# A change to a kernel

A Trainium2 kernel in raw Bass. Each change is traced through the code before it is run; then its result is given, and at the end why.

## The inputs

From the reference program:

~~~python
D_MODEL = 1024
BATCH = 1
SEQ = 1024
DEPTH = 1
DEC_BATCH = 8
DEC_SEQ = 4
PAST_LEN = 4096
PAGE_SIZE = 128
N_HEADS = 8
HEAD_DIM = 64
D_ATTN = N_HEADS * HEAD_DIM
Q_BLOCK = 128
FORGET_BIAS_MIN = 2.0
FORGET_BIAS_MAX = 12.0
D_GMLP = D_MODEL // 2
GMLP_GROUPS = 4
GMLP_GROUP_DIM = D_GMLP // GMLP_GROUPS
CHUNK = 128
N_GROUPS = 4
EXPERTS_PER_GROUP = 4
N_EXPERTS = N_GROUPS * EXPERTS_PER_GROUP
TOP_K = 2
D_EXPERT = D_MODEL // 4
ALPHA = (2.0 * DEPTH) ** 0.25
BETA = (8.0 * DEPTH) ** -0.25
LN_EPS = 1e-5
ADA_SCALE = 0.2
SPLIT_SIZES = (D_ATTN, D_ATTN, D_ATTN, N_HEADS, D_GMLP, D_GMLP, D_MODEL, D_MODEL)
SPLIT_POINTS = tuple(int(s) for s in np.cumsum(SPLIT_SIZES)[:-1])
D_IN = int(sum(SPLIT_SIZES))
kernel_name = 'fox_gmlp_hmoe_deepnorm_adaln_step'
~~~

The reference program's inputs, by name, type and shape:

~~~text
x_prompt: float32 [1, 1024, 1024]
x_sample: float32 [8, 4, 1024]
c_prompt: float32 [1, 1024]
c_sample: float32 [8, 1024]
cache_k: float32 [1, 320, 128, 8, 64]
cache_v: float32 [1, 320, 128, 8, 64]
cache_logf: float32 [1, 320, 128, 8]
page_table: int32 [8, 32]
w_ada: float32 [1, 1024, 6144]
b_ada: float32 [1, 6144]
w_in: float32 [1, 1024, 4616]
b_f: float32 [1, 8]
gmlp_ln_g: float32 [1, 512]
gmlp_ln_b: float32 [1, 512]
w_s: float32 [1, 4, 128, 128]
b_s: float32 [1, 4, 128]
w_attn_out: float32 [1, 512, 1024]
w_gmlp_out: float32 [1, 512, 1024]
w_o: float32 [1, 1024, 1024]
ln1_g: float32 [1, 1024]
ln1_b: float32 [1, 1024]
w_group_router: float32 [1, 1024, 4]
b_group_router: float32 [1, 4]
w_expert_router: float32 [1, 1024, 16]
b_expert_router: float32 [1, 16]
w_exp_gate: float32 [1, 16, 1024, 256]
w_exp_up: float32 [1, 16, 1024, 256]
w_exp_down: float32 [1, 16, 256, 1024]
ln2_g: float32 [1, 1024]
ln2_b: float32 [1, 1024]
~~~

## The kernel

This version passes the check below. Parts that the changes do not touch are left out, as marked.

~~~python
from contextlib import ExitStack
import numpy as np
import concourse.bass as bass
from concourse import mybir
F32 = mybir.dt.float32
I32 = mybir.dt.int32
ALU = mybir.AluOpType
ACT = mybir.ActivationFunctionType
AX = mybir.AxisListType
P = 128
D = 1024
KD = D // P
SEQ = 1024
DEC_B, DEC_S = 8, 4
NS = DEC_B * DEC_S
T = SEQ + NS
PT = SEQ // P
NT = PT + 1
BLK = T // 3
# ... lines 20 to 24 left out
NB = 1 + DEC_B
# ... lines 26 to 30 left out
COL_GG = COL_GA + D
# ... lines 32 to 36 left out
TILE_ROWS = [P] * PT + [NS]
# ... lines 38 to 40 left out
        self.eng, self.sem, self.base, self.n = eng, sem, 0, 0
# ... lines 42 to 46 left out
        self.before, self.per = self.base + self.n, per
# ... lines 48 to 51 left out
class Mem:
    def __init__(self, nc, ctx, tag):
        self.nc, self.ctx, self.tag, self.taken = nc, ctx, tag, []
        ctx.callback(self.release)
    def sb(self, name, shape, dt=F32):
        return self.ctx.enter_context(self.nc.sbuf_tensor(f"{self.tag}_{name}", shape, dt))
    def sem(self, name):
        self.taken.append(self.nc.alloc_semaphore(f"{self.tag}_{name}"))
        return self.taken[-1]
    def sems(self, name, n):
        return [self.sem(f"{name}{i}") for i in range(n)]
    def start(self, sems):
        for sem in sems:
            self.nc.gpsimd.sem_inc(sem, START)
        self.nc.all_engine_barrier()
    def release(self):
        if self.taken:
            self.nc.clear_and_free_semaphores(self.taken)
            self.nc.all_engine_barrier()
def modulate(nc, io, g, ps):
    with ExitStack() as ctx:
        m = Mem(nc, ctx, "mod")
        c_sb, cs = m.sb("c", [NB, D]), m.sb("cs", [NB, D])
        csT = m.sb("csT", [P, KD, NB])
        b_bc = m.sb("b_bc", [NB, 6 * D])
        ada = m.sb("ada", [NB, 6, D])
        ada_out = m.sem("ada_out")
        w = [g.arena[:, KD * T:KD * T + KD * D].rearrange("p (k n) -> p k n", k=KD), m.sb("w1", [P, KD, D])]
        x_sb, xs_sb = m.sb("x", [P, PT, D]), m.sb("xs", [NS, D])
        modT = m.sb("modT", [P, 2, KD, NB])
        hs = m.sb("hs", [P, KD, NS])
# ... lines 83 to 86 left out
        w_in = m.sems("w_in", 2)
# ... lines 88 to 95 left out
        with nc.Block() as block:
            @block.sync
            def _(sp):
                sp.dma_start(c_sb[0:1, :], io["c_prompt"]).then_inc(c_in, 16)
                sp.dma_start(c_sb[1:NB, :], io["c_sample"]).then_inc(c_in, 16)
                sp.dma_start(b_bc[:], io["b_ada"].partition_broadcast(NB).rearrange("p a n -> p (a n)")).then_inc(bias_in, 16)
                with sp.Fori(0, 3) as it:
                    for s in range(2):
                        sp.wait_ge(ada_mm[s], START + it)
                        sp.dma_start(w[s][:, :, :], w_v[:, :, bass.ds((2 * it + s) * D, D)]).then_inc(w_in[s], 16)
                for s in range(2):
                    sp.wait_ge(ada_copied[s], START + 3)
                sp.dma_start(g.ada_rows, ada[:]).then_inc(ada_out, 16)
# ... lines 109 to 127 left out
            def _(act):
# ... lines 129 to 131 left out
                for k in range(0, KD, 2):
                    for half in range(2):
                        b = 2 * ((k // 2) % 2) + half
                        act.wait_ge(xT_done[b], k // 4 + 1)
                        nc.scalar.activation(g.hT[:, k, half * 512:half * 512 + 512], ps[:, b, :], ACT.Identity,
                                             scale=modT[:, 1, k, 0:1], bias=modT[:, 0, k, 0:1]).then_inc(hT_done[b], 1)
            @block.tensor
            def _(pe):
                pe.wait_ge(silu_done, 1)
                pe.wait_ge(consts, 1)
                for k in range(KD):
                    last = nc.tensor.transpose(ps[:, 0, 16 * k:16 * k + NB], cs[:, k * P:k * P + P], g.ident[0:NB, 0:NB])
                last.then_inc(cT_done, 1)
                pe.wait_ge(cT_copied, 1)
                with pe.Fori(0, 3) as it:
                    for s in range(2):
                        pe.wait_ge(w_in[s], 16 * it + 16)
                        pe.wait_ge(ada_copied[s], START + it)
                        for k in range(KD):
                            for j in range(4):
                                last = nc.tensor.matmul(ps[32 * j:32 * j + NB, 1 + s, 0:256], csT[:, k, :],
# ... lines 153 to 157 left out
                for r in range(2):
                    for k in range(KD):
                        last = nc.tensor.transpose(ps[:, 3, 16 * (KD * r + k):16 * (KD * r + k) + NB],
                                                   ada[:, r, k * P:k * P + P], g.ident[0:NB, 0:NB])
# ... lines 162 to 176 left out
                for k in range(KD):
                    last = nc.tensor.transpose(ps[:, 0, NS * k:NS * k + NS], xs_sb[:, k * P:k * P + P],
                                               g.ident[0:NS, 0:NS])
                last.then_inc(xsT_done, 1)
            @block.vector
            def _(dve):
                link = Chain(dve, own)
                dve.wait_ge(cT_done, 1)
                nc.vector.tensor_copy(csT[:], ps[:, 0, 0:16 * KD].rearrange("p (k n) -> p k n", n=16)[:, :, 0:NB])\
                    .then_inc(cT_copied, 1)
                dve.wait_ge(bias_in, 16)
                with dve.Fori(0, 3) as it:
                    for s in range(2):
                        dve.wait_ge(ada_mm[s], START + it + 1)
                        for j in range(4):
                            last = nc.vector.tensor_tensor(
                                ada[:, bass.ds(2 * it + s, 1), 256 * j:256 * j + 256].rearrange("p a n -> p (a n)"),
                                ps[32 * j:32 * j + NB, 1 + s, 0:256],
                                b_bc[:, bass.ds((2 * it + s) * D + 256 * j, 256)], ALU.add)
                        last.then_inc(ada_copied[s], 1)
                dve.wait_ge(modT_done, 1)
                mT = ps[:, 3, 0:32 * KD].rearrange("p (r k n) -> p r k n", r=2, n=16)
                nc.vector.tensor_copy(modT[:, 0], mT[:, 0, :, 0:NB]).then_inc(modT_copied, 1)
                nc.vector.tensor_scalar(modT[:, 1], mT[:, 1, :, 0:NB], 1.0, None, ALU.add).then_inc(modT_copied, 1)
# ... lines 201 to 210 left out
                per_seq = [modT[:, r, :, 1:NB].unsqueeze(3).to_broadcast([P, KD, DEC_B, DEC_S]) for r in range(2)]
                link(nc.vector.tensor_tensor(hs[:].rearrange(seqs, s=DEC_S),
                                             ps[:, 0, 0:NS * KD].rearrange("p (k b s) -> p k b s", k=KD, s=DEC_S),
                                             per_seq[1], ALU.mult))
                link(nc.vector.tensor_tensor(g.hT[:, :, SEQ:T].rearrange(seqs, s=DEC_S),
                                             hs[:].rearrange(seqs, s=DEC_S), per_seq[0], ALU.add))
def project_in(nc, io, g, ps):
    with ExitStack() as ctx:
        m = Mem(nc, ctx, "pin")
# ... lines 220 to 222 left out
        f_x, f_e, f_u, f_l = (m.sb(n, [H, T]) for n in ("f_x", "f_e", "f_u", "f_l"))
        f_one = m.sb("f_one", [H, SEQ])
        logfT, ncumT, logf = m.sb("logfT", [H, T]), m.sb("ncumT", [H, T]), m.sb("logf", [P, NT, H])
        w_in, w_used = m.sems("w_in", 2), m.sems("w_used", 2)
# ... lines 227 to 233 left out
        w_v = io["w_in"][0].rearrange("(k p) n -> p k n", p=P)
# ... lines 235 to 237 left out
        with nc.Block() as block:
            @block.sync
            def _(sp):
# ... lines 241 to 243 left out
                with sp.Fori(0, 2) as it:
                    for s, (at, by) in enumerate(((COL_Q, COL_V - COL_Q), (COL_K, COL_GV - COL_K))):
                        sp.wait_ge(w_used[s], START + it)
                        sp.dma_start(w[s][:], w_v[:, :, bass.ds(it * by + at, 512)]).then_inc(w_in[s], 16)
# ... lines 248 to 250 left out
            def _(pe):
# ... lines 252 to 257 left out
                with pe.Fori(0, 2) as it:
                    for s in range(2):
                        pe.wait_ge(w_in[s], 16 * it + 16)
                        for t in range(NT):
                            n = s * NT + t
                            b, use, rows = n % 6, n // 6, TILE_ROWS[t]
# ... lines 264 to 280 left out
                for r, src in enumerate((logfT, ncumT)):
                    for t in range(NT):
                        rows = TILE_ROWS[t]
# ... lines 284 to 286 left out
            def evacuate(eng, copy, parity):
                with eng.Fori(0, 2) as it:
                    for n in range(GROUPS):
                        b, use, s, t = n % 6, n // 6, n // NT, n % NT
                        if b % 2 == parity:
# ... lines 292 to 294 left out
                            copy(g.z[0:TILE_ROWS[t], bass.ds(it, 1), s, t, :].rearrange("p a n -> p (a n)"),
                                 ps[0:TILE_ROWS[t], b, :]).then_inc(free[b], 1)
            @block.vector
            def _(dve):
# ... lines 299 to 321 left out
                cs = ncumT[:, SEQ:T].rearrange("h (b s) -> h b s", s=DEC_S)
                xs = f_x[:, SEQ:T].rearrange("h (b s) -> h b s", s=DEC_S)
                link(nc.vector.tensor_copy(cs[:, :, 0], xs[:, :, 0]))
                for s in range(1, DEC_S):
                    last = nc.vector.tensor_tensor(cs[:, :, s], cs[:, :, s - 1], xs[:, :, s], ALU.add)
                    if s < DEC_S - 1:
# ... lines 328 to 330 left out
                nc.vector.tensor_copy(g.ncum_new[:], ncumT[:, SEQ:T])
                dve.wait_ge(fT_done, 1)
                for r, dst in enumerate((logf, g.ncum)):
                    nc.vector.tensor_copy(dst[:, 0:PT, :], ps[:, 7, r * NT * H:(r * NT + PT) * H]
                                          .rearrange("p (t h) -> p t h", h=H)).then_inc(f_abs, 1)
                    nc.vector.tensor_copy(dst[0:NS, PT, :], ps[0:NS, 7, (r * NT + PT) * H:(r + 1) * NT * H])\
                        .then_inc(f_abs, 1)
            @block.scalar
            def _(act):
                evacuate(act, nc.scalar.copy, 1)
                act.wait_ge(f_abs, 1)
                nc.scalar.activation(f_e[:], f_l[:], ACT.Exp, scale=-1.0).then_inc(f_exp, 1)
# ... lines 343 to 350 left out
            def _(pool):
# ... lines 352 to 354 left out
                for dst, dst_s, src in ((io["new_k_prompt"], io["new_k_sample"], g.z[:, 0, 1]),
# ... lines 356 to 358 left out
                    pool.dma_start(dst_s[0].rearrange("b s h d -> (b s) (h d)"), src[0:NS, PT, :]).then_inc(out, 16)
                pool.wait_ge(f_abs, 6)
                with nc.allow_non_contiguous_dma(reason="eight columns"):
                    pool.dma_start(io["new_logf_prompt"][0, 0].rearrange(tok, p=P), logf[:, 0:PT, :]).then_inc(out, 16)
                    pool.dma_start(io["new_logf_sample"][0].rearrange("b s h -> (b s) h"), logf[0:NS, PT, :])\
                        .then_inc(out, 16)
                pool.wait_ge(out, 6 * 16)
def gmlp(nc, io, g, ps):
    with ExitStack() as ctx:
        m = Mem(nc, ctx, "gm")
        ws, wsT = m.sb("ws", [P, NGRP, P]), m.sb("wsT", [P, NGRP, P])
        ws_new = m.sb("ws_new", [NS, NGRP, NS])
# ... lines 371 to 382 left out
        with nc.Block() as block:
            @block.sync
            def _(sp):
                sp.dma_start(ws[:], io["w_s"][0].rearrange("g t s -> t g s")).then_inc(loaded, 16)
                sp.dma_start(bs[:].rearrange("p g t -> p (g t)"),
                             io["b_s"].rearrange("a g t -> a (g t)").partition_broadcast(P)
                             .rearrange("p a n -> p (a n)")).then_inc(loaded, 16)
                sp.dma_start(ln_g[:], io["gmlp_ln_g"].partition_broadcast(P).rearrange("p a n -> p (a n)")).then_inc(loaded, 16)
                sp.dma_start(ln_b[:], io["gmlp_ln_b"].partition_broadcast(P).rearrange("p a n -> p (a n)")).then_inc(loaded, 16)
                sp.wait_ge(cleared, 1)
                with nc.allow_non_contiguous_dma(reason="4x4 corners of w_s, transposed"):
                    for b in range(DEC_B):
                        at = slice(b * DEC_S, (b + 1) * DEC_S)
                        for grp in range(NGRP):
                            sp.dma_start(ws_new[at, grp, at],
                                         io["w_s"][0, grp, 0:DEC_S, 0:DEC_S].rearrange("t s -> s t")).then_inc(new_in, 16)
                sp.wait_ge(q_scaled, 1)
                sp.dma_start(g.q_rows, g.z[0:NS, 0, 0, PT, :]).then_inc(out, 16)
                sp.wait_ge(normed, NT)
                sp.dma_start(io["new_gmlp_v_sample"][0].rearrange("b s n -> (b s) n"), gv[0:NS, PT, :]).then_inc(out, 16)
                sp.wait_ge(out, 32)
            @block.gpsimd
            def _(pool):
# ... lines 406 to 411 left out
                nc.gpsimd.tensor_scalar(g.z[0:NS, 0, 0, PT, :], g.z[0:NS, 0, 0, PT, :], HD ** -0.5, None, ALU.mult)\
                    .then_inc(q_scaled, 1)
            @block.scalar
            def _(act):
                for t in range(NT):
                    at = gv[0:TILE_ROWS[t], t, :]
# ... lines 418 to 421 left out
            def _(pe):
# ... lines 423 to 427 left out
                for t in range(NT):
                    rows, b = TILE_ROWS[t], t % 2
# ... lines 430 to 436 left out
            def _(dve):
# ... lines 438 to 440 left out
                nc.vector.tensor_tensor(wsT[:], ps[:, 0, :].rearrange("p (g t) -> p g t", g=NGRP),
                                        upto[:].unsqueeze(1).to_broadcast([P, NGRP, P]), ALU.mult).then_inc(wsT_ready, 1)
                dve.wait_ge(new_in, 16 * DEC_B * NGRP)
                nc.vector.tensor_tensor(ws_new[:], ws_new[:], upto[0:NS, 0:NS].unsqueeze(1)
                                        .to_broadcast([NS, NGRP, NS]), ALU.mult).then_inc(wsT_ready, 1)
                for t in range(NT):
                    rows = TILE_ROWS[t]
# ... lines 448 to 450 left out
                for t in range(NT):
                    rows = TILE_ROWS[t]
# ... lines 453 to 459 left out
                def norm(t):
                    rows = TILE_ROWS[t]
# ... lines 462 to 466 left out
                def gate(t):
# ... lines 468 to 474 left out
                    else:
                        u = g.uT[:, :, SEQ:T]
                        spt = sp_b[b][:, :, 0:NS]
                        split = "p g (b s) -> p g b s"
                        nc.vector.tensor_tensor(spt.rearrange(split, s=DEC_S),
                                                ps[:, 1 + b, 0:NGRP * NS].rearrange("p (g b s) -> p g b s", g=NGRP, s=DEC_S),
                                                bs[:, :, 0:DEC_S].unsqueeze(2).to_broadcast([P, NGRP, DEC_B, DEC_S]),
# ... lines 482 to 489 left out
def attend_prompt(nc, io, g, ps):
# ... lines 491 to 495 left out
    for hh in range(2):
        for which in range(2):
            for half in range(2):
                groups.append(("qk", hh, which, half))
# ... lines 500 to 506 left out
    with ExitStack() as ctx:
        m = Mem(nc, ctx, "pat")
# ... lines 509 to 527 left out
        with nc.Block() as block:
# ... lines 529 to 554 left out
            def _(pe):
                pe.wait_ge(one_set, 2)
                with pe.Fori(0, H // 2) as it:
                    def group(n):
# ... lines 559 to 561 left out
                        if what == "qk":
                            hh, which, half = at
                            for i in range(4):
                                last = nc.tensor.transpose(ps[0:HA, 4 + b, i * P:(i + 1) * P],
                                                           (qa, ka)[which][:, 4 * half + i, hh, :], g.ident[:])
# ... lines 567 to 583 left out
                    def values(qb):
                        for b, count in enumerate(t_count(it, upto[2 * QB * (qb + 1) - 1])):
# ... lines 586 to 598 left out
                    for b, count in enumerate(t_count(it, 8)):
# ... lines 600 to 610 left out
            def copy_group(eng, copy, it, n):
# ... lines 612 to 614 left out
                if what == "qk":
                    hh, which, half = at
                    ins = copy(qkT[:, hh, which, half * 512:(half + 1) * 512], ps[0:HA, 4 + b, :])
# ... lines 618 to 632 left out
            def _(dve):
                with dve.Fori(0, H // 2) as it:
# ... lines 635 to 644 left out
                    def scale(u):
# ... lines 646 to 653 left out
                    for n in range(UNITS + LAG):
                        if n < UNITS:
                            row_max(n)
                        if 1 <= n <= UNITS:
                            scale(n - 1)
# ... lines 659 to 666 left out
            def _(act):
                nc.scalar.preload_act_table(ACT.Exp)
                with act.Fori(0, H // 2) as it:
                    def exps(u):
                        k, keys = u % NPB, (u // 2 + 1) * P
                        act.wait_ge(have_max, it * UNITS + u + 1)
                        if u >= NPB:
                            for b, count in enumerate(t_count(it, upto[u - NPB])):
                                act.wait_ge(t_full[b], START + count)
                        else:
                            for b, count in enumerate(t_count(it, 0)):
# ... lines 678 to 693 left out
def attend_sample(nc, io, g, ps):
    UP, QUADS = 16, 4
    R = H * DEC_S
# ... lines 697 to 699 left out
    with ExitStack() as ctx:
        m = Mem(nc, ctx, "sat")
# ... lines 702 to 705 left out
        qT, kT_new = m.sb("qT", [P, KC, NS]), m.sb("kT_new", [P, KC, NS])
# ... lines 707 to 719 left out
        own_seq = m.sb("own_seq", [R, DEC_B, NS])
        row_h = m.sb("row_h", [P, 1])
        row_q, key_q = m.sb("row_q", [R, 1]), m.sb("key_q", [R, DEC_B, NS])
        head_row = m.sb("head_row", [H, R])
        fold = m.sb("fold", [P, R])
        s_new, rsum_new, nmax_new = m.sb("s_new", [R, DEC_B, NS]), m.sb("rsum_new", [R, DEC_B]), m.sb("nmax_new", [R, DEC_B])
        p_newT = m.sb("p_newT", [NS, DEC_B * R])
        q_new, k_new, v_new = (m.sb(n, [NS, DA]) for n in ("q_new", "k_new", "v_new"))
# ... lines 728 to 734 left out
        table_in, rows_in, lf_in = m.sem("table_in"), m.sem("rows_in"), m.sems("lf_in", 2)
# ... lines 736 to 758 left out
        with nc.Block() as block:
# ... lines 760 to 796 left out
            def _(pool):
                link = Chain(pool, pool_own)
                with nc.allow_non_contiguous_dma(reason="a page's number a partition"):
                    pool.dma_start(page_rows[:], io["page_table"].rearrange("b n -> (b n)").rearrange("(a p) -> p a", p=P))\
                        .then_inc(rows_in, 16)
# ... lines 802 to 804 left out
                pool.wait_ge(rows_in, 16)
# ... lines 806 to 811 left out
                nc.gpsimd.iota(key_q[:], pattern=[[0, DEC_B * DEC_B], [1, DEC_S]], base=0, channel_multiplier=0,
                               allow_small_or_imprecise_dtypes=True).then_inc(consts, 1)
                link(nc.gpsimd.affine_select(out=head_row[:], in_=g.ones[0:H, 0:R], compare_op=ALU.is_ge, fill=0.0,
                                             base=0, pattern=[[1, R]], channel_multiplier=-DEC_S))
                nc.gpsimd.affine_select(out=head_row[:], in_=head_row[:], compare_op=ALU.is_ge, fill=0.0,
                                        base=DEC_S - 1, pattern=[[-1, R]], channel_multiplier=DEC_S).then_inc(consts, 1)
                link(nc.gpsimd.memset(own_seq[:], 0.0))
                link(nc.gpsimd.affine_select(out=own_seq[:], in_=own_seq[:], compare_op=ALU.is_ge, fill=NEG, base=0,
                                             pattern=[[-DEC_S, DEC_B], [1, NS]], channel_multiplier=0))
                nc.gpsimd.affine_select(out=own_seq[:], in_=own_seq[:], compare_op=ALU.is_ge, fill=NEG, base=DEC_S - 1,
                                        pattern=[[DEC_S, DEC_B], [-1, NS]], channel_multiplier=0).then_inc(consts, 1)
# ... lines 823 to 827 left out
                rep = [P, UP, H, DEC_S]
                def stage(b, half):
# ... lines 830 to 833 left out
                    for q in range(DEC_S):
                        nc.gpsimd.tensor_copy(
                            lf_now[:, half].rearrange("p n (h q) -> p n h q", q=DEC_S)[:, :, :, q],
                            lfT[:, :, bass.ds(b * PAGES + half * UP, UP)].rearrange("p h n -> p n h"))\
                            .then_inc(staged[half], 1)
                        nc.gpsimd.tensor_copy(
                            later_now[:, half].rearrange("p n (h q) -> p n h q", q=DEC_S)[:, :, :, q],
# ... lines 841 to 863 left out
            def _(pe):
                pe.wait_ge(new_in, 48)
                for which, src in enumerate((q_new, k_new)):
                    for c in range(KC):
                        last = nc.tensor.transpose(ps[:, 7, (which * KC + c) * NS:(which * KC + c + 1) * NS],
                                                   src[:, c * P:(c + 1) * P], g.ident[0:NS, 0:NS])
# ... lines 870 to 951 left out
                for b in range(DEC_B):
                    at = slice(b * NS, (b + 1) * NS)
# ... lines 954 to 977 left out
                for b in range(DEC_B):
                    last = nc.tensor.transpose(ps[0:NS, 0, b * R:(b + 1) * R], s_new[:, b, :], g.ident[0:R, 0:R])
# ... lines 980 to 997 left out
            def _(dve):
                link = Chain(dve, own)
                dve.wait_ge(qk_done, 1)
                qkv = ps[:, 7, 0:2 * KC * NS].rearrange("p (a c n) -> p a c n", a=2, c=KC)
# ... lines 1002 to 1005 left out
                for c in range(KC):
                    for hh in range(2):
                        at = slice(hh * HD, (hh + 1) * HD)
                        nc.vector.tensor_copy(
                            q_diag[at, c].rearrange("p b (h q) -> p b h q", q=DEC_S)[:, :, 2 * c + hh, :],
                            qT[at, c, :].rearrange("p (b q) -> p b q", q=DEC_S)).then_inc(diag_ready, 1)
# ... lines 1012 to 1024 left out
                link(nc.vector.tensor_scalar(row_mod[:], row[:], DEC_S - 1, None, ALU.bitwise_and))
# ... lines 1026 to 1066 left out
                link(nc.vector.tensor_tensor(s_new[:], ps[0:R, 0, 0:DEC_B * NS].rearrange("r (b k) -> r b k", k=NS),
# ... lines 1068 to 1070 left out
                nc.vector.tensor_tensor(s_new[:], s_new[:], nmax_new[:].unsqueeze(2).to_broadcast([R, DEC_B, NS]),
# ... lines 1072 to 1079 left out
                nc.vector.tensor_tensor(parts_m[:], top[:].unsqueeze(1).to_broadcast([DEC_B, 9, R]), parts_m[:],
# ... lines 1081 to 1085 left out
                nc.vector.tensor_tensor(parts_w[:], parts_w[:], total[:].unsqueeze(1).to_broadcast([DEC_B, 9, R]),
# ... lines 1087 to 1090 left out
                nc.vector.tensor_tensor(s_new[:], s_new[:], share_new[:].unsqueeze(2).to_broadcast([R, DEC_B, NS]),
                                        ALU.mult).then_inc(c_dve, 1)
                o_parts = o_head[:].rearrange("p (b a) d -> p b a d", a=2)
                link(nc.vector.tensor_tensor(o_parts, o_parts, share[:].unsqueeze(3).to_broadcast([P, DEC_B, 2, HD]), ALU.mult))
                dve.wait_ge(c_pe, 4)
                nc.vector.tensor_copy(p_newT[:], ps[0:NS, 0, 0:DEC_B * R]).then_inc(c_dve, 1)
# ... lines 1097 to 1107 left out
                for hh in range(2):
                    nc.vector.tensor_copy(g.aT[hh * HD:(hh + 1) * HD, :, SEQ:T].rearrange("d c (b q) -> d c b q", q=DEC_S),
                                          res[:, hh])
            @block.scalar
            def _(act):
                nc.scalar.preload_act_table(ACT.Exp)
                def exps(b, half):
                    act.wait_ge(have_max[half], b + 1)
                    act.wait_ge(prT_done[half], START + b)
                    act.wait_ge(kept[half], START + 2 * b)
                    nc.scalar.activation(pr[:, half, :], ps[:, 4 + half, :], ACT.Exp, bias=nmax[:, half:half + 1],
                                         accum_out=rsum[:, half:half + 1]).then_inc(exped[half], 1)
                def unit(b, half, before):
                    copy_keys(act, nc.scalar.copy, 1, b, half, 0)
                    if before:
                        exps(*before)
                    for pp in (1, 2, 3):
                        copy_keys(act, nc.scalar.copy, 1, b, half, pp)
                pipeline(act, unit)
                exps(DEC_B - 1, 1)
                act.wait_ge(shifted, 1)
# ... lines 1129 to 1135 stand in the diff
        w_gate = [m.sb(f"w_gate{s}", [P, 2, KD, P]) for s in range(2)]
        w_out = [m.sb(f"w_out{s}", [P, 2, KA, P]) for s in range(2)]
        sg = [m.sb(f"sg{i}", [P, 2, BLK]) for i in range(2)]
        w_loaded, full, gated, used, added = (m.sems(n, 2) for n in ("w_loaded", "full", "gated", "used", "added"))
        w_used = m.sems("w_used", 2)
        gate_v = io["w_in"][0].rearrange("(k p) n -> p k n", p=P)
        out_v = [w[0].rearrange("(k p) n -> p k n", p=P) for w in (io["w_attn_out"], io["w_gmlp_out"])]
        GROUPS = 6
        USES = GROUPS // 2
        m.start(w_used + used + added)
        with nc.Block() as block:
            @block.sync
            def _(sp):
                with sp.Fori(0, KD // 2) as it:
                    for s in range(2):
                        sp.wait_ge(w_used[s], START + it)
                        for a, at in enumerate((COL_GA, COL_GG)):
                            sp.dma_start(w_gate[s][:, a], gate_v[:, :, bass.ds((2 * it + s) * P + at, P)])\
                                .then_inc(w_loaded[s], 16)
# ... lines 1155 to 1160 stand in the diff
                    for n in range(GROUPS):
                        s, j, b = n // 3, n % 3, n % 2
                        if j == 0:
                            pe.wait_ge(w_loaded[s], 64 * it + 64)
                        pe.wait_ge(used[b], START + it * USES + n // 2)
                        at = slice(j * BLK, (j + 1) * BLK)
                        for a in range(2):
                            for k in range(KD):
                                last = nc.tensor.matmul(ps[:, 4 * b + a, 0:BLK], w_gate[s][:, a, k, :], g.hT[:, k, at],
                                                        start=(k == 0), stop=(k == KD - 1))
                        for a, src in enumerate((g.aT, g.uT)):
                            for k in range(KA):
                                last = nc.tensor.matmul(ps[:, 4 * b + 2 + a, 0:BLK], w_out[s][:, a, k, :], src[:, k, at],
                                                        start=(k == 0), stop=(k == KA - 1))
                        last.then_inc(full[b], 1)
            @block.scalar
            def _(act):
                nc.scalar.preload_act_table(ACT.Sigmoid)
                with act.Fori(0, KD // 2) as it:
                    for n in range(GROUPS):
# ... lines 1181 to 1184 left out
                        act.wait_ge(added[b], START + it * USES + n // 2)
# ... lines 1186 to 1195 left out
            def _(pool):
                with pool.Fori(0, KD // 2) as it:
                    for n in range(GROUPS):
                        s, j, b = n // 3, n % 3, n % 2
                        pool.wait_ge(used[b], START + it * USES + n // 2 + 1)
                        nc.gpsimd.tensor_tensor(
                            mT[:, bass.ds(2 * it + s, 1), j * BLK:(j + 1) * BLK].rearrange("p a n -> p (a n)"),
                            sg[b][:, 0, :], sg[b][:, 1, :], ALU.add).then_inc(added[b], 1)
class Norm:
    def __init__(self, m, eps, gain, bias):
        self.stats, self.mv, self.std = m.sb("ln_stats", [P, 2, 6]), m.sb("ln_mv", [P, 2]), m.sb("ln_std", [P, 1])
        self.eps, self.gain, self.bias = eps, gain, bias
        self.have_var, self.have_std = m.sem("have_var"), m.sem("have_std")
    def variance(self, nc, link, r, rows):
        for half in range(2):
            link(nc.vector.bn_stats(self.stats[0:rows, half, :], r[0:rows, half * 512:(half + 1) * 512]))
        nc.vector.bn_aggr(self.mv[0:rows, :], self.stats[0:rows].rearrange("p a n -> p (a n)")).then_inc(self.have_var, 1)
    def deviation(self, nc, act, t, rows):
        act.wait_ge(self.have_var, t + 1)
        nc.scalar.activation(self.std[0:rows, :], self.mv[0:rows, 1:2], ACT.Sqrt, bias=self.eps[0:rows, 0:1])\
            .then_inc(self.have_std, 1)
    def apply(self, nc, dve, link, t, out, r, rows):
        dve.wait_ge(self.have_std, t + 1)
        link(nc.vector.reciprocal(self.std[0:rows, :], self.std[0:rows, :]))
        link(nc.vector.scalar_tensor_tensor(out=r[0:rows, :], in0=r[0:rows, :], scalar=self.mv[0:rows, 0:1],
# ... lines 1221 to 1231 stand in the diff
        x_t, r_t, h_t = ([m.sb(f"{n}{i}", [P, D]) for i in range(2)] for n in ("x", "r", "h"))
        hT_t = m.sb("hT", [P, KD, P])
# ... lines 1234 to 1240 stand in the diff
        h2T_full, h2T_copied = m.sems("h2T_full", 2), m.sems("h2T_copied", 2)
        part_full, part_copied, logits_full, logits_read = (m.sem(n) for n in ("pf", "pc", "lf", "lr"))
        own, pool_own = m.sem("own"), m.sem("pool_own")
        x_rows = [io["x_prompt"][0, t * P:(t + 1) * P, :] for t in range(PT)] + [io["x_sample"].rearrange("b s d -> (b s) d")]
        def mod(which, t):
            return g.rows[which][0 if t < PT else 1]
        with nc.Block() as block:
            def store_h2(sp, t):
                rows, b = TILE_ROWS[t], t % 2
                sp.wait_ge(h2_done[b], t // 2 + 1)
# ... lines 1251 to 1264 stand in the diff
                    sp.dma_start(dst, src.partition_broadcast(P).rearrange("p a n -> p (a n)")).then_inc(par_in, 16)
                sp.wait_ge(wr_zero, 1)
                with nc.allow_non_contiguous_dma(reason="narrow router weights"):
                    for dst, src in ((w_r[:, :, 0:NG], io["w_group_router"]), (w_r[:, :, NG:NG + NEXP], io["w_expert_router"])):
                        sp.dma_start(dst, src[0].rearrange("(k p) n -> p k n", p=P)).then_inc(wr_in, 16)
                for t in range(NT):
                    rows, b = TILE_ROWS[t], t % 2
                    if t >= 2:
                        sp.wait_ge(x1_done[b], t // 2)
                    sp.dma_start(x_t[b][0:rows, :], x_rows[t]).then_inc(x_in[b], 16)
                    if t >= 1:
                        store_h2(sp, t - 1)
                store_h2(sp, NT - 1)
                for b in range(2):
                    sp.wait_ge(h2_out[b], 16 * ((NT + 1 - b) // 2))
            @block.tensor
            def _(pe):
                pe.wait_ge(w_in, 16)
                def product(t, half):
                    rows, b = TILE_ROWS[t], t % 2
                    if t >= 2:
                        pe.wait_ge(m_read[b], t // 2)
                    for k in range(KD):
                        last = nc.tensor.matmul(ps[0:rows, 2 * b + half, :], mT[:, k, t * P:t * P + rows],
                                                w_o[:, k, half * 512:(half + 1) * 512], start=(k == 0),
# ... lines 1290 to 1292 left out
                def transpose_h2(t):
                    rows, b = TILE_ROWS[t], t % 2
# ... lines 1295 to 1302 left out
                def route(t):
                    rows = TILE_ROWS[t]
# ... lines 1305 to 1312 left out
                def add_quarters(t):
                    rows = TILE_ROWS[t]
# ... lines 1315 to 1321 left out
                pe.wait_ge(wr_in, 32)
# ... lines 1323 to 1332 left out
            @block.scalar
            def _(act):
                for t in range(NT + 1):
                    if t < NT:
                        norm.deviation(nc, act, t, TILE_ROWS[t])
                    if t:
                        rows = TILE_ROWS[t - 1]
                        for half in range(2):
                            act.wait_ge(h2T_full[half], t)
                            act.wait_ge(part_full, t - 1)
                            nc.scalar.copy(hT_t[:, 4 * half:4 * half + 4, 0:rows],
                                           ps[:, 4 + half, :].rearrange("p (k n) -> p k n", k=4)[:, :, 0:rows])\
                                .then_inc(h2T_copied[half], 1)
                        act.wait_ge(part_full, t)
                        act.wait_ge(logits_full, t - 1)
                        nc.scalar.copy(part[:, 0:rows], ps[:, 6, 0:rows]).then_inc(part_copied, 1)
# ... lines 1349 to 1355 stand in the diff
                        nc.vector.tensor_scalar(at, at, 1.0, None, ALU.add).then_inc(plus_one, 1)
                link(nc.vector.tensor_reduce(fold[:], g.ident[:].rearrange("p (j r) -> p r j", j=4), AX.X, ALU.add))
                dve.wait_ge(plus_one, 6)
                dve.wait_ge(par_in, 64)
                dve.wait_ge(consts, 2)
                def logits(t):
                    rows = TILE_ROWS[t]
                    dve.wait_ge(logits_full, t + 1)
                    nc.vector.tensor_tensor(g.logits[0:rows, t, :], ps[0:rows, 7, 0:NG + NEXP], b_r[0:rows, :], ALU.add)\
                        .then_inc(logits_read, 1)
                for t in range(NT):
                    rows, b = TILE_ROWS[t], t % 2
                    r = r_t[b]
                    dve.wait_ge(m_full[b], t // 2 + 1)
                    nc.vector.tensor_tensor(r[0:rows, :], ps[0:rows, 2 * b:2 * b + 2, :].rearrange("p a n -> p (a n)"),
                                            mod("g1", t)[0:rows, :], ALU.mult).then_inc(m_read[b], 1)
# ... lines 1372 to 1382 left out
            def _(pool):
                link = Chain(pool, pool_own)
                nc.gpsimd.memset(w_r[:], 0.0).then_inc(wr_zero, 1)
# ... lines 1386 to 1388 left out
                for t in range(NT):
                    rows, b = TILE_ROWS[t], t % 2
# ... lines 1391 to 1398 left out
SLOT_TILES = (2 * T - NEXP) // P + NEXP
def route(nc, io, g, ps):
    W = NG + NEXP
    with ExitStack() as ctx:
        m = Mem(nc, ctx, "rt")
        sb = m.sb
# ... lines 1405 to 1424 left out
        with nc.Block() as block:
            @block.gpsimd
            def _(pool):
                nc.gpsimd.memset(zeros[:], 0).then_inc(consts, 1)
                nc.gpsimd.affine_select(out=valid[:], in_=g.ones[:, 0:NT], compare_op=ALU.is_ge, fill=0.0, base=T - 1,
# ... lines 1430 to 1441 left out
                for t in range(NT):
                    for i in range(2):
                        rows = TILE_ROWS[t]
# ... lines 1445 to 1462 left out
            def _(dve):
# ... lines 1464 to 1466 left out
                def first_max(out, values, maximum):
                    link(v.tensor_reduce(maximum[:], values, AX.X, ALU.max))
                    link(v.tensor_tensor(tmp[:], values, maximum[:].to_broadcast([P, NT, 4]), ALU.is_equal))
                    link(v.tensor_tensor(tmp[:], tmp[:], turn4[:], ALU.mult))
                    link(v.tensor_reduce(top[:], tmp[:], AX.X, ALU.max))
                    link(v.tensor_tensor(out[:], tmp[:], top[:].to_broadcast([P, NT, 4]), ALU.is_equal))
                dve.wait_ge(consts, 6)
                first_max(grp, lg, p_top)
                v.tensor_tensor(diff[:], lg, p_top[:].to_broadcast([P, NT, 4]), ALU.subtract).then_inc(shifted, 1)
                link(v.tensor_tensor(picked[:], g.logits[:, :, NG:W].rearrange("p t (g e) -> p t g e", g=NG),
                                     grp[:].unsqueeze(3).to_broadcast([P, NT, NG, EPG]), ALU.mult))
# ... lines 1478 to 1488 left out
                link(v.tensor_tensor(g.weight[:, 0, :].unsqueeze(2), w_sum[:], p_top[:], ALU.mult))
                link(v.tensor_tensor(g.weight[:, 1, :].unsqueeze(2), g.weight[:, 0, :].unsqueeze(2), l2[:], ALU.mult))
                link(v.tensor_tensor(grp[:], grp[:], valid[:].unsqueeze(2).to_broadcast([P, NT, 4]), ALU.mult))
                for i, e in enumerate((e1, e2)):
                    link(v.tensor_tensor(pair[i][:].rearrange("p t (g e) -> p t g e", g=NG),
                                         grp[:].unsqueeze(3).to_broadcast([P, NT, NG, EPG]),
                                         e[:].unsqueeze(2).to_broadcast([P, NT, NG, EPG]), ALU.mult))
# ... lines 1496 to 1503 left out
                link(v.tensor_tensor(over[:], total[:].unsqueeze(2).to_broadcast([P, NEXP, NT]),
                                     steps[:].unsqueeze(1).to_broadcast([P, NEXP, NT]), ALU.is_gt))
# ... lines 1506 to 1509 left out
                link(v.tensor_tensor(place[:], place[:], base[:].unsqueeze(1).to_broadcast([P, NT, NEXP]), ALU.add))
# ... lines 1511 to 1518 left out
                link(v.tensor_tensor(past[:], tile_no[:].unsqueeze(2).to_broadcast([1, SLOT_TILES, NEXP]),
                                     ends[0:1, :].unsqueeze(1).to_broadcast([1, SLOT_TILES, NEXP]), ALU.is_ge))
# ... lines 1521 to 1523 left out
def experts(nc, io, g, ps):
    KE = DE // P
    LAST = SLOT_TILES // 2 - 1
    with ExitStack() as ctx:
        m = Mem(nc, ctx, "ex")
        def two(name, shape, dt=F32):
            return [m.sb(f"{name}{s}", shape, dt) for s in range(2)]
        w_gu, w_dn = two("w_gu", [P, KD, 2 * DE]), two("w_dn", [P, KE, D])
        x, y, who = two("x", [P, D]), two("y", [P, D]), two("who", [P, 1], I32)
# ... lines 1533 to 1684 left out
def combine(nc, io, g, ps):
    with ExitStack() as ctx:
        m = Mem(nc, ctx, "cb")
        ya, yb, r_t, out_t = ([m.sb(f"{n}{i}", [P, D]) for i in range(2)] for n in ("ya", "yb", "r", "out"))
        ln_g, ln_b, eps = m.sb("ln_g", [P, D]), m.sb("ln_b", [P, D]), m.sb("eps", [P, 1])
        norm = Norm(m, eps, ln_g, ln_b)
        par_in, eps_set, own, weighted_own = m.sem("par_in"), m.sem("eps_set"), m.sem("own"), m.sem("weighted_own")
        y_in, weighted, added, scaled, summed, ready, out = (
            m.sems(n, 2) for n in ("y_in", "weighted", "added", "scaled", "summed", "ready", "out"))
        y_out = [io["y_prompt"][0, t * P:(t + 1) * P, :] for t in range(PT)] + [io["y_sample"].rearrange("b s d -> (b s) d")]
        with nc.Block() as block:
            @block.sync
            def _(sp):
                for dst, src in ((ln_g, io["ln2_g"]), (ln_b, io["ln2_b"])):
                    sp.dma_start(dst[:], src.partition_broadcast(P).rearrange("p a n -> p (a n)")).then_inc(par_in, 16)
                for t in range(NT):
                    rows, b = TILE_ROWS[t], t % 2
                    sp.wait_ge(ready[b], t // 2 + 1)
                    sp.dma_start(y_out[t], out_t[b][0:rows, :]).then_inc(out[b], 16)
                for b in range(2):
                    sp.wait_ge(out[b], 16 * ((NT + 1 - b) // 2))
            @block.gpsimd
            def _(pool):
                nc.gpsimd.memset(eps[:], EPS).then_inc(eps_set, 1)
                def gather(t):
                    rows, b = TILE_ROWS[t], t % 2
                    if t >= 2:
                        pool.wait_ge(added[b], t // 2)
                    for i, dst in enumerate((ya, yb)):
                        pool.indirect_dma_start(dst[b][0:rows, :], None, g.y_rows,
                                                bass.IndirectOffsetOnAxis(g.slot[0:rows, i, t:t + 1], 0))\
                            .then_inc(y_in[b], 16)
                gather(0)
                for t in range(NT):
# ... lines 1719 to 1729 stand in the diff
            @block.scalar
            def _(act):
# ... lines 1732 to 1740 stand in the diff
                    if t + 1 < NT:
                        weigh(t + 1)
                    norm.deviation(nc, act, t, TILE_ROWS[t])
            @block.vector
# ... lines 1745 to 1750 stand in the diff
                    dve.wait_ge(scaled[b], t // 2 + 1)
# ... lines 1752 to 1757 stand in the diff
class Shared:
    pass
def hybrid_decoder_step(nc, inputs, outputs):
    io = {**inputs, **outputs}
    g = Shared()
    with ExitStack() as ctx:
        m = Mem(nc, ctx, "g")
        def scratch(name, shape, dt=F32):
            return nc.dram_tensor(name, shape, dt, kind="Internal").ap()
        g.ada_rows = scratch("ada_rows", [NB, 6, D])
        g.q_rows = scratch("q_rows", [NS, DA])
        g.h2_rows = scratch("h2_rows", [T, D])
        g.slot_token = scratch("slot_token", [SLOT_TILES * P, 1], I32)
        g.y_rows = scratch("y_rows", [SLOT_TILES * P, D])
        ps = ctx.enter_context(nc.psum_tensor("ps", [P, 8, 512], F32))
        g.ident, g.before, g.causal = (m.sb(name, [P, P]) for name in ("ident", "before", "causal"))
        g.after, g.ones = m.sb("after", [P, 4 * P]), m.sb("ones", [P, 4 * P])
        g.ncum, g.ncum_new = m.sb("ncum", [P, NT, H]), m.sb("ncum_new", [H, NS])
        g.hT_odd, g.xT_odd = m.sems("hT_odd", 4), m.sems("xT_odd", 4)
        g.arena = m.sb("arena", [P, (KD + DA // P + NGRP) * T])
        part, at = {}, 0
        for name, k in (("hT", KD), ("aT", DA // P), ("uT", NGRP)):
            part[name] = g.arena[:, at:at + k * T].rearrange("p (k n) -> p k n", k=k)
            at += k * T
        g.hT, g.aT, g.uT = part["hT"], part["aT"], part["uT"]
        modulate(nc, io, g, ps)
        with ExitStack() as z_ctx:
            g.z = Mem(nc, z_ctx, "z").sb("z", [P, 2, 2, NT, 512])
            project_in(nc, io, g, ps)
            gmlp(nc, io, g, ps)
            attend_prompt(nc, io, g, ps)
        attend_sample(nc, io, g, ps)
        g.logits, g.weight = m.sb("logits", [P, NT, NG + NEXP]), m.sb("weight", [P, 2, NT])
        g.slot, g.slot_list = m.sb("slot", [P, 2, NT], I32), m.sb("slot_list", [P, SLOT_TILES], I32)
# ... lines 1792 to 1799 stand in the diff
            for name in ("g1", "sc2", "sh2"):
# ... lines 1801 to 1807 stand in the diff
OUTPUTS = {
    "y_prompt": (1, SEQ, D), "y_sample": (DEC_B, DEC_S, D),
    "new_k_prompt": (1, 1, SEQ, H, HD), "new_v_prompt": (1, 1, SEQ, H, HD), "new_logf_prompt": (1, 1, SEQ, H),
    "new_k_sample": (1, DEC_B, DEC_S, H, HD), "new_v_sample": (1, DEC_B, DEC_S, H, HD),
    "new_logf_sample": (1, DEC_B, DEC_S, H), "new_gmlp_v_sample": (1, DEC_B, DEC_S, DG),
}
def kernel(**inputs):
    import concourse.bacc as bacc
    from concourse.bass_utils import run_bass_kernel_spmd
    nc = bacc.Bacc("TRN2", target_bir_lowering=False, num_devices=1)
    arrays = {name: np.ascontiguousarray(a) for name, a in inputs.items()}
    ins = {name: nc.dram_tensor(name, a.shape, mybir.dt.from_np(a.dtype), kind="ExternalInput").ap()
           for name, a in arrays.items()}
    outs = {name: nc.dram_tensor(name, shape, F32, kind="ExternalOutput").ap() for name, shape in OUTPUTS.items()}
    hybrid_decoder_step(nc, ins, outs)
    result = run_bass_kernel_spmd(nc, [arrays], core_ids=[0])
    return tuple(result.results[0][name] for name in OUTPUTS)
~~~

## The check

Each version is built for the chip and then run in the instruction-level simulator with its race detector on. The run must end, and the outputs must be finite and agree with the reference within bounds. A version can fail by a data race, a semaphore race, a deadlock, NaN or inf, wrong values, a read of memory that it has not written, or a refusal by the build. The simulator fills memory that was never written with NaN and refuses most reads of bytes that still belong to an earlier tile.

## Change 1, to the kernel above

~~~diff
--- before.py
+++ after.py
@@ -1129,7 +1129,7 @@
                 nc.scalar.activation(s_new[:], s_new[:], ACT.Exp).then_inc(c_act, 1)
                 act.wait_ge(shifted, 2)
                 nc.scalar.activation(parts_w[:], parts_m[:], ACT.Exp).then_inc(c_act, 1)
-def mix(nc, io, g, ps, mT):
+def mix(nc, io, g, ps, mT, w_o, w_o_in):
     KA = DA // P
     with ExitStack() as ctx:
         m = Mem(nc, ctx, "mix")
@@ -1155,6 +1155,7 @@
                         for a in range(2):
                             sp.dma_start(w_out[s][:, a], out_v[a][:, :, bass.ds((2 * it + s) * P, P)])\
                                 .then_inc(w_loaded[s], 16)
+                sp.dma_start(w_o[:], io["w_o"][0].rearrange("(k p) n -> p k n", p=P)).then_inc(w_o_in, 16)
             @block.tensor
             def _(pe):
                 with pe.Fori(0, KD // 2) as it:
@@ -1221,11 +1222,10 @@
                                             in1=self.gain[0:rows, :], op0=ALU.subtract, op1=ALU.mult))
         return nc.vector.scalar_tensor_tensor(out=out, in0=r[0:rows, :], scalar=self.std[0:rows, 0:1],
                                               in1=self.bias[0:rows, :], op0=ALU.mult, op1=ALU.add)
-def mixer_out(nc, io, g, ps, mT):
+def mixer_out(nc, io, g, ps, mT, w_o, w_in):
     RW = 32
     with ExitStack() as ctx:
         m = Mem(nc, ctx, "mo")
-        w_o = m.sb("w_o", [P, KD, D])
         w_r = m.sb("w_r", [P, KD, RW])
         b_r = m.sb("b_r", [P, NG + NEXP])
         ln_b = m.sb("ln_b", [P, D])
@@ -1234,7 +1234,7 @@
         eps, fold = m.sb("eps", [P, 1]), m.sb("fold", [P, RW])
         part = m.sb("part", [P, P])
         norm = Norm(m, eps, g.ln_g, ln_b)
-        w_in, wr_in, wr_zero, rows_in, par_in = (m.sem(n) for n in ("w_in", "wr_in", "wr_zero", "rows_in", "par_in"))
+        wr_in, wr_zero, rows_in, par_in = (m.sem(n) for n in ("wr_in", "wr_zero", "rows_in", "par_in"))
         plus_one, consts = m.sem("plus_one"), m.sem("consts")
         x_in, m_full, m_read, x1_done, h2_done = (m.sems(n, 2) for n in ("x_in", "m_full", "m_read", "x1_done", "h2_done"))
         h2_out = m.sems("h2_out", 2)
@@ -1251,14 +1251,12 @@
                 sp.dma_start(g.h2_rows[t * P:t * P + rows, :], h_t[b][0:rows, :]).then_inc(h2_out[b], 16)
             @block.sync
             def _(sp):
-                sp.dma_start(w_o[:], io["w_o"][0].rearrange("(k p) n -> p k n", p=P)).then_inc(w_in, 16)
                 for which, at in (("g1", 2), ("sc2", 4), ("sh2", 3), ("g2", 5)):
                     sp.dma_start(g.rows[which][0], g.ada_rows[0:1, at, :].partition_broadcast(P)
                                  .rearrange("p a n -> p (a n)")).then_inc(rows_in, 16)
-                    for b in range(DEC_B):
-                        sp.dma_start(g.rows[which][1][b * DEC_S:(b + 1) * DEC_S, :],
-                                     g.ada_rows[1 + b:2 + b, at, :].partition_broadcast(DEC_S)
-                                     .rearrange("p a n -> p (a n)")).then_inc(rows_in, 16)
+                    sp.dma_start(g.rows[which][1][0:NS, :],
+                                 g.ada_rows[1:NB, at, :].unsqueeze(1).to_broadcast([DEC_B, DEC_S, D]))\
+                        .then_inc(rows_in, 16)
                 for dst, src in ((g.ln_g, io["ln1_g"]), (ln_b[:], io["ln1_b"])):
                     sp.dma_start(dst, src.partition_broadcast(P).rearrange("p a n -> p (a n)")).then_inc(par_in, 16)
                 for dst, src in ((b_r[:, 0:NG], io["b_group_router"]), (b_r[:, NG:], io["b_expert_router"])):
@@ -1349,7 +1347,7 @@
             @block.vector
             def _(dve):
                 link = Chain(dve, own)
-                dve.wait_ge(rows_in, 16 * 4 * (1 + DEC_B))
+                dve.wait_ge(rows_in, 16 * 8)
                 for which in ("g1", "sc2", "g2"):
                     for kind, rows in enumerate((P, NS)):
                         at = g.rows[which][kind][0:rows, :]
@@ -1719,11 +1717,6 @@
                     rows, b = TILE_ROWS[t], t % 2
                     if t + 1 < NT:
                         gather(t + 1)
-                    pool.wait_ge(weighted[b], 2 * (t // 2) + 2)
-                    if t >= 2:
-                        pool.wait_ge(ready[b], t // 2)
-                    nc.gpsimd.tensor_tensor(r_t[b][0:rows, :], ya[b][0:rows, :], yb[b][0:rows, :], ALU.add)\
-                        .then_inc(added[b], 1)
                     pool.wait_ge(added[b], t // 2 + 1)
                     nc.gpsimd.tensor_tensor(r_t[b][0:rows, :], r_t[b][0:rows, :],
                                             g.rows["g2"][0 if t < PT else 1][0:rows, :], ALU.mult).then_inc(scaled[b], 1)
@@ -1732,9 +1725,8 @@
                 def weigh(t):
                     rows, b = TILE_ROWS[t], t % 2
                     act.wait_ge(y_in[b], 32 * (t // 2) + 32)
-                    for i, at in enumerate((ya, yb)):
-                        nc.scalar.activation(at[b][0:rows, :], at[b][0:rows, :], ACT.Copy,
-                                             scale=g.weight[0:rows, i, t:t + 1]).then_inc(weighted[b], 1)
+                    nc.scalar.activation(ya[b][0:rows, :], ya[b][0:rows, :], ACT.Copy,
+                                         scale=g.weight[0:rows, 0, t:t + 1]).then_inc(weighted[b], 1)
                 act.wait_ge(eps_set, 1)
                 weigh(0)
                 for t in range(NT):
@@ -1745,6 +1737,15 @@
             def _(dve):
                 link = Chain(dve, own)
                 dve.wait_ge(par_in, 32)
+                def add(t):
+                    rows, b = TILE_ROWS[t], t % 2
+                    if t >= 2:
+                        dve.wait_ge(ready[b], t // 2)
+                    dve.wait_ge(weighted[b], t // 2 + 1)
+                    nc.vector.scalar_tensor_tensor(out=r_t[b][0:rows, :], in0=yb[b][0:rows, :],
+                                                   scalar=g.weight[0:rows, 1, t:t + 1], in1=ya[b][0:rows, :],
+                                                   op0=ALU.mult, op1=ALU.add).then_inc(added[b], 1)
+                add(0)
                 for t in range(NT):
                     rows, b = TILE_ROWS[t], t % 2
                     r = r_t[b]
@@ -1752,6 +1753,8 @@
                     link(nc.vector.scalar_tensor_tensor(out=r[0:rows, :], in0=g.x1[0:rows, t, :], scalar=ALPHA,
                                                         in1=r[0:rows, :], op0=ALU.mult, op1=ALU.add))
                     norm.variance(nc, link, r, rows)
+                    if t + 1 < NT:
+                        add(t + 1)
                     if t >= 2:
                         dve.wait_ge(out[b], 16 * (t // 2))
                     norm.apply(nc, dve, link, t, out_t[b][0:rows, :], r, rows).then_inc(ready[b], 1)
@@ -1792,8 +1795,9 @@
         g.tile_expert = m.sb("tile_expert", [1, SLOT_TILES], I32)
         g2 = m.sb("g2", [P, 2, D])
         with ExitStack() as m_ctx:
-            mT = Mem(nc, m_ctx, "m").sb("mT", [P, KD, T])
-            mix(nc, io, g, ps, mT)
+            m_mem = Mem(nc, m_ctx, "m")
+            mT, w_o, w_o_in = m_mem.sb("mT", [P, KD, T]), m_mem.sb("w_o", [P, KD, D]), m_mem.sem("w_o_in")
+            mix(nc, io, g, ps, mT, w_o, w_o_in)
             g.x1 = g.arena[:, 0:NT * D].rearrange("p (t n) -> p t n", t=NT)
             at = NT * D
             g.rows = {"g2": (g2[:, 0, :], g2[:, 1, :])}
@@ -1801,7 +1805,7 @@
                 g.rows[name] = (g.arena[:, at:at + D], g.arena[:, at + D:at + 2 * D])
                 at += 2 * D
             g.ln_g = g.arena[:, at:at + D]
-            mixer_out(nc, io, g, ps, mT)
+            mixer_out(nc, io, g, ps, mT, w_o, w_o_in)
         route(nc, io, g, ps)
         experts(nc, io, g, ps)
         combine(nc, io, g, ps)
~~~

### Trace

1. The diff, hunk by hunk.
- `mix` gains the arguments `w_o`, `w_o_in`.
- The sync queue of `mix` loads `w_o` after its loop, +16 on `w_o_in`.
- `mixer_out` takes `w_o`, `w_in` as arguments; its own `w_o` tensor goes.
- `w_in` leaves `mo`'s semaphores.
- The `w_o` load leaves `mixer_out`; eight sample-row DMAs per name become one broadcast DMA on `rows_in`.
- The `rows_in` wait goes from 576 to 128.
- `combine`, GpSimd: the add into `r_t` goes, with its waits on `weighted` and `ready`.
- `combine`, ScalarE: only `ya` is scaled; `weighted` gets +1 per tile.
- `combine`, VectorE: new `add(t)` reads `yb`, `ya`, `g.weight`, writes `r_t`, increments `added`; `add(0)` comes first.
- `add(t + 1)` follows `norm.variance`.
- `m_mem` holds `mT`, `w_o` ([128, 8, 1024] fp32) and `w_o_in`.
- The call of `mixer_out` passes them.

2. `w_o`: is it loaded before it is read? Writer: the DMA in `mix`, `.then_inc(w_o_in, 16)`. Reader: the matmuls of `product`, after `pe.wait_ge(w_in, 16)`, where `w_in` is now `w_o_in`. One DMA feeds that semaphore, so 16 means all data has landed. Does the count survive the end of `mix`? `release` clears only `self.taken` of the `mix` Mem; `w_o_in` belongs to `m_mem`, whose callback runs when `m_ctx` closes, after `mixer_out`. The wait precedes that clear through the barrier in `mo`'s release.

3. The DMA may be in flight when `mix` ends. Can it hit bytes that someone else owns? `w_o` is allocated before `mix`'s tensors and lives through `mixer_out`, so `mo`'s tensors take other bytes. The earlier owners of those bytes (`attend_sample` and before) ended with `all_engine_barrier()` in `release`, and `m.start` in `mix` adds another barrier before the DMA is issued. Neighbours on the sync queue use `w_loaded`, which PE awaits up to 64·3+64 = 256, unaffected by the new semaphore.

4. Space during `mix`, bytes per partition: arena (8+4+4)·1056·4 = 67,584; `mT` 33,792; `w_o` 32,768; `g2` 8,192; `w_gate` 2·8,192; `w_out` 2·4,096; `sg` 2·2,816; `ident`, `before`, `causal`, `after`, `ones` 5,632; routing tensors under 2,000. The sum is about 180,200, against roughly 208 KiB (212,992) usable. Any `mix` tensor in unprinted lines is not counted. `mixer_out` holds the same tensors as before, so its total is unchanged.

5. The broadcast DMA. Source: `g.ada_rows[1:NB, at, :]` is [8, 1024]; `unsqueeze(1)` and the broadcast give [8, 4, 1024] with steps 6144, 0, 1. Destination: [32, 1024], partitions from dim 0, each element named once. Element order: source (b, s, d) maps to row 4b+s; b=0 fills rows 0–3 from `ada_rows[1]`, b=3 rows 12–15 from `ada_rows[4]`, b=7 rows 28–31 from `ada_rows[8]`. The old loop gave rows `b*4..b*4+3` from `ada_rows[1+b]`: identical. The Trainium skill, "DMA: Bandwidth & Descriptors", states that a source may repeat elements while a destination may not; the repeat is on the DRAM source here, and the last dim is contiguous. Both sides hold 32,768 elements. Whether the builder pairs a 3-D source with a 2-D destination, the Trainium skill does not say.

6. `rows_in`: four names × two DMAs × 16 = 128 = `16 * 8`. The old constant 16·4·9 = 576 matched 36 DMAs. The wait is for the full total, so no partial count meets it. GpSimd's reads of `sh2`/`sc2` rows are in left-out lines; no printed line there waits on `rows_in`.

7. `combine`, counts per slot: NT = 9, b=0 serves t = 0,2,4,6,8, b=1 serves t = 1,3,5,7. `weigh(t)` raises `weighted[b]` to t//2+1; `add(t)` waits for `t // 2 + 1`: t=0→1, t=1→1, t=4→3, t=8→5. `added[b]` reaches t//2+1 at `add(t)`; GpSimd's multiply waits for the same value. Could ScalarE run ahead so that another increment meets the wait? `weigh(t+2)` needs `y_in[b]` from `gather(t+2)`, which waits `added[b] >= (t+2)//2`, that is `add(t)` complete. One increment alone can meet each wait.

8. `yb` is now read by VectorE without a wait on `y_in`. Is it landed? `weigh(t)` starts after `act.wait_ge(y_in[b], 32 * (t // 2) + 32)`, which covers both gathers, and `add(t)` waits on that activation's completion. The order holds through `weighted[b]`. Overwrite of `ya`, `yb` by `gather(t+2)` waits on `added[b]`, incremented by the instruction that reads both. `g.weight[:, 1]` is written in `route`, before two release barriers.

9. `r_t[b]`: the removed GpSimd block carried `pool.wait_ge(weighted...)` and `pool.wait_ge(ready[b], t // 2)`; both reappear in `add`. The last reader of `r_t[b]` for tile t−2 is the final instruction of `norm.apply`, which increments `ready[b]` to (t−2)//2+1 = t//2. For `add(2)`, issued in trip t=1, `ready[0] >= 1` comes from trip 0 on the same engine, already issued; for `add(8)` in trip 7, `ready[0] >= 4` comes from trip 6. The same-engine write-after-read is thus covered by a semaphore. GpSimd's multiply of tile t−2 precedes that apply through `scaled[b]`. GpSimd's multiply of tile t follows `added[b]`, and VectorE reads `r` again after `scaled[b]`.

10. Neighbours on VectorE. Before `add(t+1)` stands `bn_aggr`, which reads `stats` and writes `mv`; after it comes `reciprocal` on `std`, behind `have_std`. `add(t+1)` touches the other slot's `r_t`, `ya`, `yb`, and reads `g.weight`. It carries `added` and is not passed to `link`; the body of `Chain` is left out. All operands are SBUF fp32 starting at partition 0, one quadrant, in the form `scalar_tensor_tensor` with a [rows, 1] pointer scalar; for t=8, rows = 32.

11. Deadlock? GpSimd: gather(0), gather(1), multiply(0) after `added[0]>=1`, gather(2) after `added[0]>=1`, multiply(1) after `added[1]>=1`. ScalarE: weigh(0), weigh(1), deviation(0), weigh(2), deviation(1). VectorE: add(0), trip 0 up to variance, add(1) needing weigh(1), apply(0) needing deviation(0). In trip t, `add(t+1)` needs weigh(t+1), which needs deviation(t−1) (variance t−1 done) and gather(t+1), which needs multiply(t−1) and add(t−1), all earlier. Middle: add(5) needs gather(5), after `added[1]>=2` from add(3). Last: trip 8 has no add and no gather. Every wait points backwards.

12. Values: `yb*w1 + ya` with `ya` already times `w0` equals the old sum in fp32.

13. Weighing. No fault follows from the printed lines. The riskiest new accesses are PE's read of `w_o` across two blocks, closed by `pe.wait_ge(w_in, 16)` on a semaphore that outlives `mix`, and VectorE's read of `yb`, closed by `dve.wait_ge(weighted[b], t // 2 + 1)` behind the `y_in` wait. The open point is the builder's handling of the broadcast DMA shapes. The forecast is that the version passes.

Verdict before the run: it passes the check (chance of passing: 77 in 100).

### Result

The version passed the check.

## Why change 1 passed

A near version failed with a data race:

~~~text
RaceCondition: Single-core race (core 0)
WRITE(cb_r0) without proper synchronization with prior op READ(cb_r0) which is DVE instruction #1019, but this WRITE is only synchronized with DVE instructions through #1018.
[cut]
~~~

From that version to this one:

~~~diff
--- before.py
+++ after.py
@@ -1740,4 +1740,6 @@
                 def add(t):
                     rows, b = TILE_ROWS[t], t % 2
+                    if t >= 2:
+                        dve.wait_ge(ready[b], t // 2)
                     dve.wait_ge(weighted[b], t // 2 + 1)
                     nc.vector.scalar_tensor_tensor(out=r_t[b][0:rows, :], in0=yb[b][0:rows, :],
@@ -1748,10 +1750,10 @@
                     rows, b = TILE_ROWS[t], t % 2
                     r = r_t[b]
-                    if t + 1 < NT:
-                        add(t + 1)
                     dve.wait_ge(scaled[b], t // 2 + 1)
                     link(nc.vector.scalar_tensor_tensor(out=r[0:rows, :], in0=g.x1[0:rows, t, :], scalar=ALPHA,
                                                         in1=r[0:rows, :], op0=ALU.mult, op1=ALU.add))
                     norm.variance(nc, link, r, rows)
+                    if t + 1 < NT:
+                        add(t + 1)
                     if t >= 2:
                         dve.wait_ge(out[b], 16 * (t // 2))
~~~

The easiest place to break was `add(t)`, which moves the write of `r_t[b]` from GpSimd to VectorE. The last reader of `r_t[b]` for tile t−2 is the final `scalar_tensor_tensor` of `norm.apply`, also on VectorE, and it increments `ready[b]` to (t−2)//2+1 = t//2. The line `dve.wait_ge(ready[b], t // 2)` makes the write wait for that read to complete.

The near version lacked this wait and issued `add(t + 1)` at the top of the trip, so `add(2)` came directly after the apply of tile 0, with only `weighted[b]` awaited. Its message names a WRITE of `cb_r0` against a READ that is DVE instruction #1019, synchronized only through #1018: likely that apply's final instruction, which is not passed to `link`. In the original kernel `pool.wait_ge(ready[b], t // 2)` protected the same read against the write of `r_t[b]`, then made by GpSimd.

The rule comes from the message: for the race detector, queue order on VectorE does not order a write after a read; a wait or an explicit drain must. The Trainium skill, "VectorE: DVE Perf Modes", measures this for read-after-write only. With `add(t + 1)` behind the linked instructions of trip t, the move alone may cover it too: not run. The pass settles nothing about the chip.

The trace in hindsight. Step 9 decided it: it traced the removed GpSimd waits into `add` and matched `ready[0] >= 1` for `add(2)` and `ready[0] >= 4` for `add(8)`. The last step ranked `w_o` and `yb` as riskiest and omitted this write to `r_t`, where the near version failed. The result settles step 5's doubt: the builder accepts the [8, 4, 1024] source with the [32, 1024] destination. It also settles that the tensors which step 4 summed to about 180,200 bytes fit. Steps 4, 6 and 10 rested on left-out lines: the constants `DA` and `NGRP` (the allocation lines of `mix` are all printed), GpSimd's row reads, the body of `Chain`.

To carry over. When a write to a double-buffered tile moves onto the engine that last reads that tile, check that the wait on the last reader's completion semaphore moves with it, and look at which instruction stands directly before the write; the race detector does not accept VectorE's queue order alone.
